# A change to a kernel

A Trainium2 kernel in raw Bass. Each change is traced through the code before it is run; then its result is given, and at the end why.

## The inputs

From the reference program:

~~~python
D_MODEL = 1024
BATCH = 1
SEQ = 256
DEPTH = 4
GRID_W = 64
CTX_LEN = 256
N_MIXERS = 3
Q_BLOCK = 128
ROPE_THETA = 10000.0
EPS = 1e-6
NEG_INF = -1e30
CONV_WIDTH = 3
N_MOD = 6
A_HEADS = 8
A_KV_HEADS = 2
A_HEAD_DIM = D_MODEL // A_HEADS
FILTER_BANDS = 16
FILTER_EMB_DIM = 1 + 2 * FILTER_BANDS
FILTER_WIDTH = 64
FILTER_SIN_FREQ = 1.0
DECAY_TARGET = 1e-2
DECAY_FAST_PCT = 0.3
DECAY_SLOW_PCT = 1.5
C_HEADS = 16
C_KV_HEADS = 2
C_HEAD_DIM = D_MODEL // C_HEADS
WINDOW = 128
D_FF = 2816
N_A = (DEPTH + 2) // 3
N_B = (DEPTH + 1) // 3
N_C = DEPTH // 3
kernel_name = "hybrid_interleaved_dit_ctx_prefix"
_drawn_inputs = setup_inputs
def setup_inputs(seed: int = 0) -> dict:
    key = jax.random.key(seed)
    ks = iter(jax.random.split(key, 40))
    def nrm(shape, scale=1.0):
        return jax.random.normal(next(ks), shape, jnp.float32) * scale
    d = D_MODEL
    a_cols = (A_HEADS + 2 * A_KV_HEADS) * A_HEAD_DIM
    c_cols = (C_HEADS + 2 * C_KV_HEADS) * C_HEAD_DIM
    return {
        'x': nrm((BATCH, SEQ, d)),
        'c': nrm((BATCH, d)),
        'ctx': nrm((BATCH, CTX_LEN, d)),
        'c_ctx': nrm((d,)),
        'mod_w': nrm((DEPTH, d, N_MOD * d), d ** -0.5),
        'mod_b': nrm((DEPTH, N_MOD * d), 0.02),
        'norm_g': 1.0 + nrm((DEPTH, 4, d), 0.05),
        'ffn_w_up': nrm((DEPTH, d, 2 * D_FF), d ** -0.5),
        'ffn_conv_w': nrm((DEPTH, CONV_WIDTH, D_FF), CONV_WIDTH ** -0.5),
        'ffn_conv_b': nrm((DEPTH, D_FF), 0.02),
        'ffn_w_down': nrm((DEPTH, D_FF, d), D_FF ** -0.5),
        'a_w_qkv': nrm((N_A, d, a_cols), d ** -0.5),
        'a_q_gain': 1.0 + nrm((N_A, A_HEAD_DIM), 0.05),
        'a_k_gain': 1.0 + nrm((N_A, A_HEAD_DIM), 0.05),
        'a_w_out': nrm((N_A, A_HEADS * A_HEAD_DIM, d), (A_HEADS * A_HEAD_DIM) ** -0.5),
        'b_w_in': nrm((N_B, d, 3 * d), d ** -0.5),
        'b_b_in': nrm((N_B, 3 * d), 0.02),
        'b_conv_w': nrm((N_B, CONV_WIDTH, 3 * d), CONV_WIDTH ** -0.5),
        'b_conv_b': nrm((N_B, 3 * d), 0.02),
        'b_f_w1': nrm((N_B, FILTER_EMB_DIM, FILTER_WIDTH), FILTER_EMB_DIM ** -0.5),
        'b_f_b1': nrm((N_B, FILTER_WIDTH), 0.1),
        'b_f_w2': nrm((N_B, FILTER_WIDTH, FILTER_WIDTH), FILTER_WIDTH ** -0.5),
        'b_f_b2': nrm((N_B, FILTER_WIDTH), 0.1),
        'b_f_w3': nrm((N_B, FILTER_WIDTH, FILTER_WIDTH), FILTER_WIDTH ** -0.5),
        'b_f_b3': nrm((N_B, FILTER_WIDTH), 0.1),
        'b_f_w4': nrm((N_B, FILTER_WIDTH, 2 * d), FILTER_WIDTH ** -0.5),
        'b_skip': nrm((N_B, d)),
        'b_w_out': nrm((N_B, d, d), d ** -0.5),
        'b_b_out': nrm((N_B, d), 0.02),
        'c_w_qkv': nrm((N_C, d, c_cols), d ** -0.5),
        'c_b_qkv': nrm((N_C, c_cols), 0.02),
        'c_sink': nrm((N_C, C_HEADS)),
        'c_w_out': nrm((N_C, C_HEADS * C_HEAD_DIM, d), (C_HEADS * C_HEAD_DIM) ** -0.5),
        'c_b_out': nrm((N_C, d), 0.02),
    }
def setup_inputs(seed=0):
    import zlib
    import numpy as np
    out = dict(_drawn_inputs(seed))
    spreads = {}
    factors = {'ffn_conv_b': 4.547,
     'a_q_gain': 4.871,
     'a_k_gain': 4.345,
     'b_b_in': 3.776,
     'b_conv_b': 4.085,
     'b_b_out': 23.629,
     'c_b_qkv': 4.864,
     'c_sink': 8.0,
     'c_b_out': 4.963}
    for name, (base, spread) in spreads.items():
        noise = np.random.default_rng([zlib.crc32(name.encode()), seed]).standard_normal(out[name].shape)
        drawn = base * np.exp(spread * noise) if base else spread * noise
        out[name] = jnp.asarray(drawn.astype(out[name].dtype))
    for name, factor in factors.items():
        out[name] = (out[name] * factor).astype(out[name].dtype)
    return out
~~~

## The kernel

This version passes the check below. Parts that the changes do not touch are left out, as marked.

~~~python
import math
from contextlib import ExitStack
import numpy as np
import concourse.bass as bass
from concourse import mybir
F32 = mybir.dt.float32
F32R = mybir.dt.float32r
ALU = mybir.AluOpType
ACT = mybir.ActivationFunctionType
AX = mybir.AxisListType
P = 128
D = 1024
KT = D // P
SEQ = 256
CTX = 256
TOK = SEQ + CTX
DEPTH = 4
GRID_W = 64
DFF = 2816
FM = DFF // P
EPS = 1e-6
TW = 256
HW = D // 2
A_HEADS, A_KV, A_DH = 8, 2, 128
C_HEADS, C_KV, C_DH = 16, 2, 64
FEMB, FW = 33, 64
NMOD = 6
# ... lines 28 to 37 stand in the diff
    ROW0[_name] = _n
    _n += _k
NPAR = -(-_n // P)
TILES = []
FIRST = {}
for _i in range(DEPTH):
# ... lines 44 to 131 left out
def build(nc, a, out):
    es = ExitStack()
    with es:
        def sem(name):
            return es.enter_context(nc.semaphore(name))
# ... lines 137 to 140 left out
        def place(name, shape, dt=F32, at=None):
# ... lines 142 to 147 left out
        H = place("h", [P, 4, D])
        U_AT = cur[0]
        UH = place("u_hi", [P, KT, TOK], F32R)
        UL = place("u_lo", [P, KT, TOK], F32R)
        UHF = place("gate_mlp", [P, KT, TOK], at=U_AT)
        ULF = place("u_raw", [P, KT, TOK], at=U_AT + 4 * KT * TOK)
# ... lines 154 to 157 left out
        W_AT = cur[0]
        RAW = place("w_raw", [P, 3, KT * TW])
        WL = place("w_lo", [P, 3, KT * TW], F32R, at=W_AT)
        WH = place("w_hi", [P, 3, KT * TW], F32R)
        SQ_AT = cur[0]
        SQ = place("squares", [P, 2, TOK])
        CV = place("conv", [P, 2, TOK])
        MR = place("mod_raw", [P, 2, 2, HW])
        MA_AT = cur[0]
        MA = [place("mod_acc0", [P, 2, HW]), place("mod_acc1", [P, 2, HW], at=SQ_AT)]
        par = place("par", [P, NPAR * P])
        ident_t = place("ident", [P, P + 3])
        ones = place("ones", [P, P])
        S2 = place("silu_c", [P, 2 * KT + 30])
        SEL = place("one_hot", [P, 32 + MB - 1])
# ... lines 173 to 180 left out
        coef = place("coef", [P, 2, 2, KT])
# ... lines 182 to 188 left out
        ident = ident_t[:, 0:P]
# ... lines 190 to 192 left out
        DIAG = CV[:, 1, :].rearrange("p (b t) -> p b t", b=4)
# ... lines 194 to 210 left out
        (QK, KD, VT, RT, RC, MROW, PT, PB) = region(
            ("qkv", [P, 12, TOK], 0), ("k_dup", [P, C_KV, TOK], None), ("v_tok", [P, 4, 2 * P], None),
            ("rope_tmp", [P, 2, TOK], None), ("rope_tab", [P, ROPE_COLS], None), ("mod_rows", [P, 2, TW], None),
            ("probs_t", [P, 4, 3, TOK], 4 * (20 * TOK + ROPE_COLS)), ("probs", [P, 6, TOK + 8], None))
        (PR,) = region(("par_rows", [P, NPAR, P], 4 * (26 * TOK + ROPE_COLS) + 16 * D))
# ... lines 216 to 220 left out
        YS, VX, IF = region(("y_spec", [P, 2, 4, 512], 4 * (16 * TOK + 5 * D + 12 * P)),
                            ("x1v_tok", [P, 2, 2, 512], None), ("idft", [P, 4, SEQ], None))
        MG = [None] * 4
        MG += region(*((f"mod_unit{s}", [P, KT, TW], 8 * D * (s - 4)) for s in range(4, 8)))
        MG += region(*((f"mod_unit{s}", [P, KT, TW], 4 * (20 * TOK + ROPE_COLS) + 8 * D * (s - 8)) for s in range(8, 11)))
        FA = place("f_act", [P, 2, SEQ], at=SQ_AT)
        FT = place("f_arg", [P, 2, SEQ], at=SQ_AT + 8 * SEQ)
        VC = place("v_conv", [P, 2, TOK], at=MA_AT)
# ... lines 229 to 234 left out
        modp = es.enter_context(nc.psum_tensor("modp", [P, 512], F32))
        hi2 = es.enter_context(nc.psum_tensor("hi2", [P, 2, 512], F32))
        bank = [lo4[:, 0, :], lo4[:, 1, :], lo4[:, 2, :], lo4[:, 3, :], stat[:, :], modp[:, :], hi2[:, 0, :], hi2[:, 1, :]]
        raw_in = [sem("raw_in0"), sem("raw_in1"), sem("raw_in2")]
        hi_ready, lo_ready, tile_done = sem("hi_ready"), sem("lo_ready"), sem("tile_done")
# ... lines 240 to 245 stand in the diff
        consts_set, par_turned, par_ready, silu_ready = (sem("consts_set"), sem("par_turned"), sem("par_ready"),
                                                         sem("silu_ready"))
        x_done, x_sq, x_base, x_root, x_t = (sem("x_done"), sem("x_sq"), sem("x_base"), sem("x_root"),
                                             sem("x_t"))
        b_hi, b_lo, two_set = sem("b_hi"), sem("b_lo"), sem("two_set")
        h_added, h_sq, h_rooted, diag_ready = sem("h_added"), sem("h_sq"), sem("h_rooted"), sem("diag_ready")
        u_turned, u_diff = sem("u_turned"), sem("u_diff")
        gr_turned, gr_rows, gs_out, g_in, b_in = (sem("gr_turned"), sem("gr_rows"), sem("gs_out"), sem("g_in"),
                                                  sem("b_in"))
        c_in = sem("c_in")
        uh_ready, u_ready = sem("uh_ready"), sem("u_ready")
        group_in = [None] * 4 + [sem(f"group_in{g}") for g in range(4, len(MG))]
        group_done, group_rows, group_cols = sem("group_done"), sem("group_rows"), sem("group_cols")
# ... lines 259 to 261 left out
        q_evac, q_sq, q_turned, q_root, q_cos, q_roped = (sem("q_evac"), sem("q_sq"), sem("q_turned"), sem("q_root"),
                                                          sem("q_cos"), sem("q_roped"))
        v_turned, v_ready = sem("v_turned"), sem("v_ready")
# ... lines 265 to 272 left out
        c_turned, c_vt, c_fwd, c_fly, c_prod, c_y = (sem("c_turned"), sem("c_vt"), sem("c_fwd"), sem("c_fly"),
                                                     sem("c_prod"), sem("c_y"))
        c_inv, c_gated, c_hi, c_lo = sem("c_inv"), sem("c_gated"), sem("c_hi"), sem("c_lo")
        dve_chain = sem("dve_chain")
# ... lines 277 to 279 left out
        ATT = [i for i in range(DEPTH) if KIND[i] != 1]
        EV = {i: 12 if KIND[i] == 0 else 10 for i in ATT}
        HEADS = {i: A_HEADS if KIND[i] == 0 else C_HEADS for i in ATT}
        KINDS = {i: 3 if NL[i] == TOK else 2 for i in ATT}
        STEP = {i: 1 if KIND[i] == 0 else 2 for i in ATT}
        HALVES = {i: [(g * STEP[i] + e, t) for g in range(HEADS[i] // STEP[i]) for t in range(KINDS[i])
# ... lines 286 to 292 stand in the diff
            return 10 * len([j for j in ATT if j < i])
        def norms_ahead(i):
            return 3 * len([j for j in ATT if j < i and KIND[j] == 0])
        PAIRS = []
        for i in range(DEPTH):
# ... lines 298 to 300 left out
        def released(q):
            ph, i, t = PAIRS[q]
            if ph == "in" and KIND[i] != 1:
                return q_evac, ahead(EV, i) + sum(len(cs) for cs in CH[i][:t + 1])
            if ph == "in":
                return z_evac, 2 * t + 2
            return (conv_done, i * FM + t + 2) if t % 2 == 0 else (mf_ready, i * FM + t + 1)
# ... lines 308 to 322 left out
        OV = [NL[k // 2] // SEQ for k in range(2 * DEPTH)]
        UV = [2 if k % 2 == 0 else OV[k] for k in range(2 * DEPTH)]
        U0 = [KT * sum(UV[:k]) for k in range(2 * DEPTH)]
        XN = [2 * v for v in OV]
        X0N = [sum(XN[:k]) for k in range(2 * DEPTH)]
        B0 = [2 * sum(UV[:k]) for k in range(2 * DEPTH)]
        GATES_AT = [16 * sum(OV[:k + 1]) for k in range(2 * DEPTH)]
        XTILES = [2 if k % 2 == 0 else 6 for k in range(2 * DEPTH)]
        XFIRST = [FIRST["down" if k % 2 else "out", k // 2] for k in range(2 * DEPTH)]
# ... lines 332 to 339 left out
        def x_ready(k, h, b):
            if b == XN[k] - 1:
                return tile_done, XFIRST[k] + XTILES[k] * (h + 1)
            return x_done, 2 * (X0N[k] - k) + h * (XN[k] - 1) + b + 1
        def x_count(k, h, b):
            return 2 * X0N[k] + h * XN[k] + b + 1
        def has_bias(k):
            return k % 2 == 0 and KIND[k // 2] > 0
        def mods_final(k):
# ... lines 349 to 356 stand in the diff
            e = 4 * (b % 2) + 2 * h
            return ULF[:, e:e + 2, b // 2 * SEQ:(b // 2 + 1) * SEQ]
# ... lines 359 to 376 left out
        UNITS = {t: list(range(4 * t, 4 * t + 4)) for t in range(2, 6)}
# ... lines 378 to 390 left out
        for n, ks in MODS.items():
            for x in ks:
                late = x == ks[-1] and n not in [f + 8 for f in XFIRST[1::2]]
                if late:
                    MID.setdefault(n + 2, []).append(x)
                else:
                    END.setdefault(n + 1, []).append(x)
        scratch = nc.dram_tensor("gates_scratch", (DEPTH, 4 * KT, P), F32, kind="Internal").ap()
# ... lines 399 to 408 stand in the diff
                name, j, r0, nr, c0, w = TILES[n]
                if n >= 3:
                    sp.wait_ge(tile_done, n - 2)
                src = a[name][j, r0 * P:(r0 + nr) * P, c0:c0 + w].rearrange("(k p) n -> p k n", p=P)
                sp.dma_start(RAW[:, n % 3, 0:nr * w].rearrange("p (k n) -> p k n", n=w),
                             src).then_inc(raw_in[n % 3], 16)
            def mod(k):
                layer, r = divmod(k, 2 * MB)
                if k >= MOD0 + 2:
                    sp.wait_ge(mod_step, 4 * (k - MOD0 - 1))
                src = a["mod_w"][layer, (r % 4) * 2 * P:(r % 4 + 1) * 2 * P, (r // 4) * HW:(r // 4 + 1) * HW]
                sp.dma_start(MR[:, k % 2, :, :], src.rearrange("(k p) n -> p k n", p=P)).then_inc(mod_in[k % 2], 16)
            def unit(r):
                if r >= 7:
                    sp.wait_ge(group_done, 1 if r == 7 else r - 3 if r < 11 else r - 2)
                s = unit_slot(r)[0]
                at = UNIT_COLS[r] * TW
                sp.dma_start(MG[s][:, :, :], a["mod_w"][0, :, at:at + TW].rearrange(
                    "(k p) n -> p k n", p=P)).then_inc(group_in[s], 16)
            for t in range(4):
# ... lines 429 to 436 stand in the diff
            sp.dma_start(sinkb[:, :], a["c_sink"].broadcast_to([P, C_HEADS])).then_inc(start_in, 16)
            for r in range(8, 11):
                unit(r)
            for n in range(NT):
                raw(n + 3)
# ... lines 442 to 454 left out
        def _(pe):
            mm = nc.tensor.matmul
# ... lines 457 to 479 left out
            def unit_rows(r):
                s, loaded = unit_slot(r)
                pe.wait_ge(group_in[s], loaded)
                if r > 0:
                    pe.wait_ge(group_rows, r)
                for k in range(KT):
                    j = 32 * (k % 4)
                    last = mm(modp[j:j + 32, TW:2 * TW], S2[:, 2 * k:2 * k + 32], MG[s][:, k, :], start=(k < 4), stop=(k >= 4))
                last.then_inc(group_done, 1)
                turning.append(r)
            def unit_cols():
                if not turning:
                    return
                r = turning.pop()
                pe.wait_ge(group_rows, r + 1)
                for cc in range(2):
                    c = 2 * UNIT_COLS[r] + cc
                    last = mm(modp[:, c:c + NMOD * KT + 1:NMOD * KT], MROW[:, r % 2, cc * P:(cc + 1) * P], pick,
                              start=True, stop=True)
                last.then_inc(group_cols, 1)
            def tile(n, q, N, hi, lo, first, last, kt0=0, arrive=None, s0=0, done=True, after=None, free=()):
# ... lines 501 to 508 left out
                l3 = WL[:, n % 3, 0:nr * w].rearrange("p (k n) -> p k n", n=w)
                for k in range(nr):
                    if arrive:
                        arrive(kt0 + k)
                    for m in range(w // P):
# ... lines 514 to 518 left out
                        ins = mm(o, l3[:, k, c], x, start=False, stop=(last and k == nr - 1))
# ... lines 520 to 524 left out
                    if n in UNITS and k % 2 == 1:
                        unit_cols()
                        unit_rows(UNITS[n][k // 2])
                if done:
# ... lines 529 to 534 stand in the diff
                    if k < 0:
                        return ()
                    last = (0, XN[k] - 1) if t == 0 else (1, XN[k] - 1)
                    return (x_sq, x_count(k, *last)), (x_t, x_count(k, *last))
                V = UV[sub]
                for v in range(V):
                    ts = [t for t in range(2) if v * SEQ < widths[t]]
                    for t in ts:
                            late = v == 0 and V > 1 and t == 1
                            tile(n + t, q + t, (v + 1) * SEQ, UH, UL, True, True, s0=v * SEQ,
                                 free=evacuated_out(t) if v == 0 else (),
                                 arrive=(lambda k, v=v: pe.wait_ge(*u_part(sub, v, k))) if t == ts[0] else None,
                                 after=(lambda k: u_turns(sub, 1, (6, 7)) if k == 2 else None) if late else None,
# ... lines 548 to 550 left out
            def u_turns(k, v, cs):
                pe.wait_ge(diag_ready, B0[k] + 2 * v + 2)
                for c in cs:
                    if v == 0 and k > 0 and c == 4:
                        pe.wait_ge(x_sq, x_count(k - 1, 0, 2 if XN[k - 1] > 2 else 1))
                        pe.wait_ge(x_t, x_count(k - 1, 0, 2 if XN[k - 1] > 2 else 1))
                    if v == 0 and k > 0 and c == 6 and XN[k - 1] > 2:
                        pe.wait_ge(x_sq, x_count(k - 1, 1, 2))
                        pe.wait_ge(x_t, x_count(k - 1, 1, 2))
                    if v == 1 and c == 0:
                        pe.wait_ge(*u_part(k, 0, KT - 1))
                    if v == 1 and c == 6:
# ... lines 563 to 571 stand in the diff
                def step(n, h, b, j, kt, first, last):
                    h3, l3 = [W[:, n % 3, 0:TILES[n][3] * HW].rearrange("p (k n) -> p k n", n=HW) for W in (WH, WL)]
                    o, s = x_bank(h, b), slice(b * P, (b + 1) * P)
                    mm(o, X[:, kt + j, s], h3[:, j, :], start=first, stop=False)
                    mm(o, X[:, kt + j, s], l3[:, j, :], start=False, stop=False)
                    return mm(o, Y[:, kt + j, s], h3[:, j, :], start=False, stop=last)
                def enter(h, b):
# ... lines 579 to 581 left out
                    elif b == 3:
                        pe.wait_ge(x_sq, x_count(k, 0, 3))
                        pe.wait_ge(x_t, x_count(k, 0, 3))
# ... lines 585 to 621 left out
                for b in range(NB):
                    if nt == 2:
                        enter(1, b)
                    for x in range(2):
                        if b == 0:
                            pe.wait_ge(lo_ready, n + x + 1)
                        nr, kt = TILES[n + x][3], kts[nt - 2 + x]
                        for j in range(nr):
                            ins = step(n + x, 1, b, j, kt, nt == 2 and not has_bias(k) and x + j == 0, x == 1 and j == nr - 1)
                        if b == NB - 1:
                            ins.then_inc(tile_done, 1)
                    finished(1, b, ins)
                    if b == 0:
                        for x in MID.get(n, []) + END.get(n, []) + MID.get(n + 1, []):
# ... lines 636 to 652 stand in the diff
                    pe.wait_ge(mod_final, r // 2)
                unit_rows(r)
# ... lines 655 to 660 stand in the diff
                    for e in range(2):
                        b = 2 * v + e
                        at = (c % 2) * SEQ + e * P
                        last = mm(start_slot(p, v)[:, at:at + P], H[:, b, c * P:(c + 1) * P], DIAG[:, b, :],
                                  start=True, stop=True)
                    last.then_inc(u_turned, 1)
            def start_part(p, n):
                if p == 0:
                    pe.wait_ge(lo_ready, n + 1)
                h3, l3 = [W[:, n, :].rearrange("p (k n) -> p k n", n=TW) for W in (WH, WL)]
                for k in (2 * p, 2 * p + 1):
                    if n == 0:
                        pe.wait_ge(*u_part(0, 1, k))
                    for m in range(2):
                        o, c = bank[2 * n + m], slice(m * P, (m + 1) * P)
                        mm(o, h3[:, k, c], UH[:, k, :], start=(k == 0), stop=False)
                        mm(o, h3[:, k, c], UL[:, k, :], start=False, stop=False)
                        last = mm(o, l3[:, k, c], UH[:, k, :], start=False, stop=(k == KT - 1))
# ... lines 679 to 691 stand in the diff
                start_turns(1, v)
                unit_cols()
            start_unit(5)
            unit_cols()
# ... lines 696 to 769 left out
            def attention(i, issued):
                G, A = ahead(NH, i), KIND[i] == 0
                KN, W = KINDS[i], STEP[i]
                part = HEADS[i] // 2
                def turn(x):
# ... lines 775 to 778 left out
                    elif x == 0:
                        pe.wait_ge(*released(PAIR0["in", i] + 4))
                    p = PB[:, x % 6, :]
                    for kt in range(4 if t < 2 else 2):
                        for b in range(1 if t < 2 else 2):
                            at = kt * (1 if t < 2 else 2) + b
                            src = kt * P if t < 2 else (CTX if A else CTX + 4) * b + kt * P
                            last = nc.tensor.transpose(t_bank(i, x)[:, at * P:(at + 1) * P], p[:, src:src + P], ident)
                    last.then_inc(p_turned, 1)
                def pv(g, piece):
                    heads = range(W * g, W * g + W)
# ... lines 790 to 796 stand in the diff
                    pe.wait_ge(p_evac, G + W * (KN * g + max(2, piece + 1)))
                    for u in range(2):
                        kt = 2 + u if piece == 2 else 2 * piece + u
                        for h in heads:
# ... lines 801 to 803 left out
                            if A:
                                last = mm(o_bank(i, g)[:, s], VT[:, kt, kv * P:(kv + 1) * P], src,
                                          start=(kt == 0 or piece == 2 and u == 0), stop=(kt == 3))
                            else:
                                e = C_DH * (h % 2)
                                last = mm(o_bank(i, g)[e:e + C_DH, s], VT[:, kt, kv * C_DH:(kv + 1) * C_DH], src,
# ... lines 810 to 909 left out
            for i in range(DEPTH):
                N = NL[i]
                n0, q0 = FIRST["in", i], PAIR0["in", i]
                if KIND[i] == 1:
# ... lines 914 to 916 left out
                    for t in range(2, 12):
                        tile(n0 + t, q0 + t, TOK, UH, UL, True, True,
                             after=(lambda k: turn_x1v(2) if k == 5 else None) if t == 11 else None)
# ... lines 920 to 928 left out
                else:
                    if i > 0:
                        first_tiles(n0, q0, 2 * i, (N, TOK))
                    issued = 0 if KIND[i] == 2 else 3 if i == 0 else 4
                    def after(k, i=i, t=0, issued=issued):
                        for j in TURN_AT[i].get(t, {}).get(k, []):
                            turn_q(i, j)
# ... lines 936 to 944 stand in the diff
                        issued += STEP[i]
                    for j in range(VCH[i]):
                        turn_v(i, j)
                    attention(i, issued)
                    arrive = lambda k, G=ahead(GROUPS, i): pe.wait_ge(ao_lo, G + k + 1)
                    free = lambda b, i=i: ((p_evac, ahead(NH, i) + NH[i]),) if b < 2 else ((ao_lo, ahead(GROUPS, i) + GROUPS[i] - 3 + b),)
                x_phase(2 * i, UH, UL, arrive, free)
                n0, q0 = FIRST["up", i], PAIR0["up", i]
# ... lines 953 to 955 left out
                x_phase(2 * i + 1, MH, ML, lambda k, b=i * FM: pe.wait_ge(ml_ready, b + k + 1),
                        lambda b, q=q0 + FM: (released(q - 2 + b // 2),))
        @block.scalar
        def _(act):
            f = nc.scalar.activation
            def hi(n):
                if n >= NT:
                    return
                words = TILES[n][3] * TILES[n][5]
                act.wait_ge(raw_in[n % 3], 16 * (n // 3 + 1))
                f(WH[:, n % 3, 0:words], RAW[:, n % 3, 0:words], ACT.Copy).then_inc(hi_ready, 1)
# ... lines 967 to 975 left out
            def h_square(k, b):
                if k:
                    act.wait_ge(h_added, X0N[k - 1] + b + 1)
                    dst = gated_row(k - 1, b)
                    src = row(H[:, b, :], 4)
                else:
# ... lines 982 to 984 left out
                    dst, src = XJ[:, :], H[:, b, :]
                f(dst, src, ACT.Square, accum_out=HSUM[:, b:b + 1]).then_inc(h_sq, 1)
            def h_root(k, b):
                act.wait_ge(h_sq, B0[k] + b + 1)
                f(R2[:, 0, b:b + 1], HSUM[:, b:b + 1], ACT.Sqrt, scale=1.0 / D, bias=eps[:, :]).then_inc(h_rooted, 1)
            def u_his(k, v):
                s, shift = slice(v * SEQ, (v + 1) * SEQ), 3 * KT * (k % 2)
# ... lines 992 to 998 stand in the diff
                f(GR[0:4 * KT, :], modp[0:4 * KT, 2 * P:3 * P], ACT.Copy).then_inc(gr_rows, 1)
            def x_phase(k):
                n0, nt, NB = XFIRST[k], XTILES[k], XN[k]
                for t in range(nt):
                    hi(n0 + t + 2)
# ... lines 1004 to 1028 left out
            def bias_hi(i):
                act.wait_ge(b_in, 16 * KIND[i])
                f(BS[:, :], (BH if KIND[i] == 1 else BA)[:, :], ACT.Copy).then_inc(b_hi, 1)
            def unit_row(r):
                act.wait_ge(group_done, r + 1)
# ... lines 1034 to 1043 stand in the diff
            for b in range(4):
                h_square(0, b)
                h_root(0, b)
            def start_his(p, v):
                act.wait_ge(mod_final, p + 1)
                act.wait_ge(u_turned, 4 * p + 2 * v + 2)
# ... lines 1050 to 1061 stand in the diff
            start_his(1, 0)
            start_his(1, 1)
            unit_row(5)
            unit_row(6)
            start_his(2, 0)
            unit_row(7)
            start_his(2, 1)
            start_his(3, 0)
            start_his(3, 1)
            def exps(i, x):
                G, A = ahead(NH, i), KIND[i] == 0
                h, t = HALVES[i][x]
                sl = small[:, x % 6, :, :]
                p = PB[:, x % 6, :]
                act.wait_ge(s_max, G + x + 1)
                if not A:
# ... lines 1078 to 1080 left out
                if t < 2:
                    if A:
                        src, dst, sc = s_bank(x), p[:, 0:TOK], q_scale[:, 0, 4 * h + t:4 * h + t + 1]
                    else:
                        src, dst, sc = p[:, 0:TOK + 1], p[:, 0:TOK + 1], -1.0
                    last = f(dst, src, ACT.Exp, scale=sc, bias=sl[:, 1, 0:1], accum_out=sl[:, 2, 0:1])
                else:
                    for b in range(2):
                        if A:
                            s = slice(b * CTX, (b + 1) * CTX)
                            src, dst, sc = s_bank(x)[:, s], p[:, s], q_scale[:, 0, 4 * h + 2 + b:4 * h + 3 + b]
# ... lines 1092 to 1096 left out
            def attention_in(i):
                n0, q0, A = FIRST["in", i], PAIR0["in", i], KIND[i] == 0
                def q_norm(r):
                    act.wait_ge(q_turned, turns_ahead(i) + TURNS[i].index(r) + 1)
                    if r == 7:
                        nb = NL[i] // P
                        f(q_scale[:, 0, :].rearrange("p (h b) -> p h b", b=4)[:, :, 0:nb],
                          bank[4][:, 0:4 * A_HEADS].rearrange("p (h b) -> p h b", b=4)[:, :, 0:nb], ACT.Sqrt,
                          scale=1.0 / A_DH, bias=eps[:, :]).then_inc(q_root, 1)
# ... lines 1106 to 1108 left out
                def evac(t):
                    b0 = 2 * ((q0 + t) % 2)
                    for m, c in enumerate(CH[i][t]):
                        if A and c < 10:
                            N = NL[i] if c < 8 else TOK
                            src = bank[b0 + m][:, 0:N]
                            j = TURNS[i].index(c)
                            if j >= 4:
                                act.wait_ge(q_turned, turns_ahead(i) + j - 3)
                            f(q_square(j)[:, 0:N], src, ACT.Square)
# ... lines 1119 to 1125 stand in the diff
                    for k in range(KT):
                        for j in TURN_AT[i].get(t, {}).get(k, []):
                            if A and TURNS[i][j] >= 7:
                                q_norm(TURNS[i][j])
                        if n0 + t in UNITS and k % 2 == 1:
# ... lines 1131 to 1146 left out
            def attention(i):
                G, GG = ahead(NH, i), ahead(GROUPS, i)
                KN, W = KINDS[i], STEP[i]
# ... lines 1150 to 1269 left out
        def _(dve):
# ... lines 1271 to 1276 left out
            def lo(n):
                if n >= NT:
                    return
                words = TILES[n][3] * TILES[n][5]
                dve.wait_ge(hi_ready, n + 1)
                tt(WL[:, n % 3, 0:words], RAW[:, n % 3, 0:words], WH[:, n % 3, 0:words].bitcast(F32),
                   ALU.subtract).then_inc(lo_ready, 1)
# ... lines 1284 to 1360 left out
            def o_base(k):
                NB = XN[k]
                dve.wait_ge(x_sq, x_count(k, 0, NB - 1))
                ts(SB[:, 0:NB], SS[:, 0, 0:NB], 1.0 / D, EPS, ALU.mult, ALU.add).then_inc(x_base, 1)
            def residual(k, b):
                dve.wait_ge(x_root, X0N[k] + b + 1)
                link(nc.vector.reciprocal(R1[:, 1, b:b + 1], R1[:, 0, b:b + 1]))
                dve.wait_ge(x_t, x_count(k, 1, b))
                x = row(H[:, b, :], 4)
                stt(x, gated_row(k, b), R1[:, 1, b:b + 1], x, ALU.mult, ALU.add).then_inc(h_added, 1)
            def diagonal(k, b):
                dve.wait_ge(h_rooted, B0[k] + b + 1)
                link(nc.vector.reciprocal(R2[:, 1, b:b + 1], R2[:, 0, b:b + 1]))
                ts(DIAG[:, b, :], ident, R2[:, 1, b:b + 1], None, ALU.mult).then_inc(diag_ready, 1)
            def u_los(k, v):
# ... lines 1376 to 1382 stand in the diff
                    if c + 1 < KT:
                        difference(c + 1)
                    dve.wait_ge(u_diff, n + c + 1)
                    ts(UL[:, c, s], ULF[:, c, s], modv[:, v, shift + c:shift + c + 1], None, ALU.add).then_inc(u_ready, 1)
            def x_phase(k):
                n0, nt, NB = XFIRST[k], XTILES[k], XN[k]
# ... lines 1389 to 1425 left out
            nc.vector.memset(two_f[0:1, :], 1.0)
            nc.vector.memset(two_f[P // 2:P // 2 + 1, :], 1.0).then_inc(two_set, 1)
# ... lines 1428 to 1443 stand in the diff
            def rope(i, j):
                r = TURNS[i][j]
# ... lines 1446 to 1476 left out
            def attention(i):
                G, GG, A = ahead(NH, i), ahead(GROUPS, i), KIND[i] == 0
                KN, W = KINDS[i], STEP[i]
# ... lines 1480 to 1651 left out
            for i in range(DEPTH):
# ... lines 1653 to 1661 left out
                V = N // SEQ
                def halves(x):
                    return x[:, 0:N].rearrange("p (v t) -> p v t", v=V)
                for s in range(FM // 2):
# ... lines 1666 to 1681 left out
                    for m in range(2):
                        c = 2 * s + m
                        dve.wait_ge(tile_done, n0 + 2 * s + 2)
                        dve.wait_ge(silu_done, i * FM + c + 1)
                        tt(CV[:, m, 0:N], CV[:, m, 0:N], bank[2 * ((q0 + 2 * s + 1) % 2) + m][:, 0:N],
                           ALU.mult).then_inc(mf_ready, 1)
                    for k in mods_at(n0 + 2 * s + 1):
                        mod(k)
                x_phase(2 * i + 1)
# ... lines 1691 to 1697 stand in the diff
                    pool.dma_start(scratch[k // 2], GR[0:4 * KT, :]).then_inc(gs_out, 16)
                    pool.wait_ge(gs_out, 8 * k + 16)
                for v in range(OV[k]):
# ... lines 1701 to 1712 left out
            def sinks(i):
                G = ahead(NH, i)
# ... lines 1715 to 1753 left out
            for i in range(DEPTH):
# ... lines 1755 to 1771 left out
                for c in range(FM):
                    pool.wait_ge(mh_ready, i * FM + c + 1)
# ... lines 1774 to 1796 stand in the diff
def QCOS(i, j):
    return (sum(10 if KIND[k] == 0 else 8 for k in range(i) if KIND[k] != 1)
            + sum(KIND[i] == 0 or r < 8 for r in TURNS[i][:j]))
_INS = ["x", "c", "ctx", "c_ctx", "mod_w", "mod_b", "norm_g", "ffn_w_up", "ffn_conv_w", "ffn_conv_b", "ffn_w_down",
        "a_w_qkv", "a_q_gain", "a_k_gain", "a_w_out", "b_w_in", "b_b_in", "b_conv_w", "b_conv_b", "b_f_w1", "b_f_b1",
# ... lines 1802 to 1816 left out
~~~

## The check

Each version is built for the chip and then run in the instruction-level simulator with its race detector on. The run must end, and the outputs must be finite and agree with the reference within bounds. A version can fail by a data race, a semaphore race, a deadlock, NaN or inf, wrong values, a read of memory that it has not written, or a refusal by the build. The simulator fills memory that was never written with NaN and refuses most reads of bytes that still belong to an earlier tile. The race detector takes semaphore waits and drains, with what follows from them, as order. Queue order serves between TensorE's matmuls and transposes, except in the row-tile case below; on another engine it does not order a compute instruction's write after an earlier compute instruction's read, whatever the distance. It also counts as data races, when nothing orders them, two engines on one PSUM bank and 32-partition quadrant, reads included; two matmuls from different row tiles of one tiling mode into one bank and quadrant; and two Pool instructions in which different Q7 cores both read or both write the same 16 partitions, the cores being counted from each operand's start partition. A wait on an engine's compute instruction covers its earlier compute instructions. Most reads of SBUF or PSUM bytes last written under another tensor's name are refused, padding included.

## Change 1, to the kernel above

~~~diff
--- before.py
+++ after.py
@@ -28,10 +28,10 @@
 MB = NMOD * D // TW
 NFREQ = 2 * SEQ
 KIND = [i % 3 for i in range(DEPTH)]
-ROWS = [("norm_g", DEPTH * 4 * KT), ("ffn_conv_w", DEPTH * 3 * FM), ("ffn_conv_b", DEPTH * FM),
-        ("mod_b", DEPTH * NMOD * KT), ("c", KT), ("c_ctx", KT), ("a_q_gain", 2), ("a_k_gain", 2),
-        ("b_b_in", 3 * KT), ("b_conv_w", 9 * KT), ("b_conv_b", 3 * KT), ("b_b_out", KT),
-        ("c_b_qkv", 10), ("c_b_out", KT)]
+ROWS = [("norm_g", DEPTH * 4 * KT), ("mod_b", DEPTH * NMOD * KT), ("c", KT), ("c_ctx", KT), ("b_b_in", 3 * KT),
+        ("b_conv_b", 3 * KT), ("ffn_conv_w", DEPTH * 3 * FM), ("ffn_conv_b", DEPTH * FM), ("a_q_gain", 2), ("a_k_gain", 2),
+        ("b_conv_w", 9 * KT), ("c_b_qkv", 10)]
+EARLY = 3
 ROW0 = {}
 _n = 0
 for _name, _k in ROWS:
@@ -240,6 +240,7 @@
         mod_in = [sem("mod_in0"), sem("mod_in1")]
         mod_step, mod_reduced, mod_final = sem("mod_step"), sem("mod_reduced"), sem("mod_final")
         mod_rows, mod_cols = sem("mod_rows"), sem("mod_cols")
+        rows_late = sem("rows_late")
         rows_in, rows_clear, const_in, x_in, tab_in = (sem("rows_in"), sem("rows_clear"), sem("const_in"),
                                                        sem("x_in"), sem("tab_in"))
         start_in = sem("start_in")
@@ -286,7 +287,7 @@
                       for e in range(STEP[i])] for i in ATT}
         NH = {i: len(HALVES[i]) for i in ATT}
         GROUPS = {i: HEADS[i] // STEP[i] for i in ATT}
-        VCH = {i: 2 if KIND[i] == 0 else 1 for i in ATT}
+        VCH = {i: 0 if KIND[i] == 0 else 1 for i in ATT}
         def ahead(per, i):
             return sum(per[j] for j in ATT if j < i)
         def turns_ahead(i):
@@ -349,8 +350,9 @@
             return k // 2 + 5
         def start_slot(p, v):
             return bank[(4, 6, 7)[(2 * p + v) % 3]]
-        def u_slot(v, c):
-            return bank[(4, 6, 2 if v == 0 else 7, 7 if v == 0 else 4)[c // 2]][:, (c % 2) * SEQ:(c % 2 + 1) * SEQ]
+        def u_slot(k, v, c):
+            banks = (3, 7, 2, 4) if k and XN[k - 1] == 2 else (4, 6, 2, 7) if v == 0 else (4, 6, 7, 4)
+            return bank[banks[c // 2]][:, (c % 2) * SEQ:(c % 2 + 1) * SEQ]
         def gated(k, b, h):
             if k % 2 == 0:
                 return TO[:, b, 2 * h:2 * h + 2, :]
@@ -399,10 +401,6 @@
         block = es.enter_context(nc.Block())
         @block.sync
         def _(sp):
-            sp.dma_start(ident_t[:, :], a["k_ident"]).then_inc(const_in, 16)
-            sp.wait_ge(rows_clear, 1)
-            for dst, src in row_loads(a, PR)[0::2]:
-                sp.dma_start(dst, src).then_inc(rows_in, 16)
             def raw(n):
                 if n >= NT:
                     return
@@ -429,8 +427,8 @@
                 src = a["x"] if t < 2 else a["ctx"]
                 sp.dma_start(H[:, t, :], src[0, (t % 2) * P:(t % 2) * P + P, :]).then_inc(x_in if t < 2 else c_in, 16)
             for r in range(8):
-                if r in (2, 3):
-                    raw(r - 2)
+                if r in (0, 3):
+                    raw(r // 3)
                 unit(r)
             raw(2)
             sp.dma_start(RC[:, 0:2 * SEQ + P], a["k_rope_a"]).then_inc(start_in, 16)
@@ -529,6 +527,24 @@
                     ins.then_inc(tile_done, 1)
                     for x in END.get(n, []):
                         reduce_mod(x)
+            def value_tile(n, q, after):
+                b0 = 2 * (q % 2)
+                pe.wait_ge(*released(q - 2))
+                pe.wait_ge(lo_ready, n + 1)
+                h3, l3 = [W[:, n % 3, :].rearrange("p (k n) -> p k n", n=TW) for W in (WH, WL)]
+                for b in range(4):
+                    o, t = bank[b0 + b // 2][:, (b % 2) * TW:(b % 2 + 1) * TW], slice(b * P, (b + 1) * P)
+                    for k in range(KT):
+                        mm(o, UH[:, k, t], h3[:, k, :], start=(k == 0), stop=False)
+                        mm(o, UH[:, k, t], l3[:, k, :], start=False, stop=False)
+                        last = mm(o, UL[:, k, t], h3[:, k, :], start=False, stop=(k == KT - 1))
+                        step = (b * KT + k) // 4
+                        if k % 4 == 3:
+                            after(step)
+                            if n in UNITS and step % 2 == 1:
+                                unit_cols()
+                                unit_rows(UNITS[n][step // 2])
+                last.then_inc(tile_done, 1)
             def first_tiles(n, q, sub, widths):
                 def evacuated_out(t):
                     k = sub - 1
@@ -563,9 +579,19 @@
                         pe.wait_ge(*u_part(k, 1, 1))
                     for e in range(2):
                         b = 2 * v + e
-                        last = mm(u_slot(v, c)[:, e * P:(e + 1) * P], H[:, b, c * P:(c + 1) * P], DIAG[:, b, :],
+                        last = mm(u_slot(k, v, c)[:, e * P:(e + 1) * P], H[:, b, c * P:(c + 1) * P], DIAG[:, b, :],
                                   start=True, stop=True)
                     last.then_inc(u_turned, 1)
+            def block_turns(k):
+                pe.wait_ge(x_sq, x_count(k - 1, 1, 0))
+                pe.wait_ge(x_t, x_count(k - 1, 1, 0))
+                for b in range(2):
+                    pe.wait_ge(diag_ready, B0[k] + b + 1)
+                    for c in range(KT):
+                        ins = mm(u_slot(k, 0, c)[:, b * P:(b + 1) * P], H[:, b, c * P:(c + 1) * P], DIAG[:, b, :],
+                                 start=True, stop=True)
+                        if b == 1:
+                            ins.then_inc(u_turned, 1)
             def x_phase(k, X, Y, arrive, free):
                 n0, nt, NB = XFIRST[k], XTILES[k], XN[k]
                 kts = [sum(TILES[n0 + t][3] for t in range(x)) for x in range(nt)]
@@ -636,17 +662,26 @@
                             reduce_mod(x)
                     if b == 0 and k % 2 and k // 2 + 1 < DEPTH:
                         turn_mod(k // 2 + 1)
-                    if b == NB // 2 and k + 1 < 2 * DEPTH:
+                    if b == 1 and NB == 2 and k + 1 < 2 * DEPTH:
+                        block_turns(k + 1)
+                    elif b == NB // 2 and k + 1 < 2 * DEPTH:
                         u_turns(k + 1, 0, range(KT))
                         if k % 2:
                             turn_gates(k // 2 + 1)
             pe.wait_ge(const_in, 16)
-            pe.wait_ge(rows_in, 16 * N_ROW_DMAS)
-            for t in range(NPAR):
-                last = nc.tensor.transpose(bank[6 + t // 4][:, (t % 4) * P:(t % 4 + 1) * P], PR[:, t, :], ident)
-            last.then_inc(par_turned, 1)
+            def turn_rows(ts):
+                for t in ts:
+                    last = nc.tensor.transpose(bank[6 if t < EARLY else 7][:, (t if t < EARLY else t - EARLY) * P:][:, 0:P],
+                                               PR[:, t, :], ident)
+                last.then_inc(par_turned, 1)
+            def idle_products(n):
+                for _ in range(n):
+                    mm(bank[3][:, 0:P], ident, PR[:, 0, :], start=True, stop=True)
+            pe.wait_ge(rows_in, 16 * N_ROW_DMAS[0])
+            turn_rows(range(EARLY))
+            idle_products(12)
             pe.wait_ge(consts_set, 1)
-            pe.wait_ge(par_ready, 2)
+            pe.wait_ge(par_ready, 1)
             pe.wait_ge(silu_ready, 1)
             def start_unit(r):
                 if r % 2 == 0 and r > 0:
@@ -655,6 +690,8 @@
             def start_turns(p, v):
                 if p == 0:
                     pe.wait_ge(diag_ready, 2 * v + 2)
+                if 2 * p + v == 2:
+                    pe.wait_ge(par_ready, 2)
                 if 2 * p + v >= 3:
                     pe.wait_ge(u_ready, 2 * (2 * p + v - 2))
                 for c in (2 * p, 2 * p + 1):
@@ -679,13 +716,15 @@
                 if p == 3:
                     last.then_inc(tile_done, 1)
             for r in range(2):
+                start_turns(0, r)
                 start_unit(r)
                 unit_cols()
-            start_turns(0, 0)
-            start_turns(0, 1)
+            idle_products(6)
             start_unit(2)
             start_part(0, 0)
             unit_cols()
+            pe.wait_ge(rows_late, 16 * N_ROW_DMAS[1])
+            turn_rows(range(EARLY, NPAR))
             start_part(0, 1)
             for v in range(2):
                 start_unit(3 + v)
@@ -790,7 +829,8 @@
                     s = slice(SEQ, TOK) if piece == 2 else slice(0, SEQ)
                     if piece == 0:
                         if g == 0:
-                            pe.wait_ge(v_ready, ahead(VCH, i) + VCH[i])
+                            if not A:
+                                pe.wait_ge(v_ready, ahead(VCH, i) + VCH[i])
                             pe.wait_ge(*released(PAIR0["in", i] + 5))
                         if g >= 2:
                             pe.wait_ge(ao_lo, ahead(GROUPS, i) + g - 1)
@@ -936,9 +976,11 @@
                         if t == 5 and k == 6:
                             for x in range(issued):
                                 scores(i, [x])
-                    for t in range(2, 6):
+                    for t in range(2, 6 if KIND[i] else 5):
                         tile(n0 + t, q0 + t, TOK if t == 5 else N, UH, UL, True, True,
                              after=lambda k, t=t, after=after: after(k, t=t))
+                    if KIND[i] == 0:
+                        value_tile(n0 + 5, q0 + 5, lambda k, after=after: after(k, t=5))
                     unit_cols()
                     while issued < 4 and i > 0:
                         scores(i, range(issued, issued + STEP[i]))
@@ -992,7 +1034,7 @@
                 act.wait_ge(mod_final, mods_final(k))
                 for c in range(KT):
                     act.wait_ge(u_turned, U0[k] + KT * v + (c | 1) + 1)
-                    f(UH[:, c, s], u_slot(v, c), ACT.Identity, scale=coef[:, v, k % 2, c:c + 1],
+                    f(UH[:, c, s], u_slot(k, v, c), ACT.Identity, scale=coef[:, v, k % 2, c:c + 1],
                       bias=modv[:, v, shift + c:shift + c + 1]).then_inc(uh_ready, 1)
             def gate_rows(i):
                 act.wait_ge(gr_turned, i + 1)
@@ -1034,10 +1076,10 @@
                 if r >= 2:
                     act.wait_ge(group_cols, r - 1)
                 f(MROW[:, r % 2, :], modp[:, TW:2 * TW], ACT.Copy).then_inc(group_rows, 1)
-            act.wait_ge(rows_clear, 1)
-            for dst, src in row_loads(a, PR)[1::2]:
+            act.dma_start(ident_t[:, :], a["k_ident"]).then_inc(const_in, 16)
+            for dst, src in row_loads(a, PR)[0]:
                 act.dma_start(dst, src).then_inc(rows_in, 16)
-            act.wait_ge(par_ready, 2)
+            act.wait_ge(par_ready, 1)
             act.wait_ge(consts_set, 1)
             f(S2[:, 0:2 * KT:2], col("c", 0, KT), ACT.Silu)
             f(S2[:, 1:2 * KT:2], col("c_ctx", 0, KT), ACT.Silu).then_inc(silu_ready, 1)
@@ -1050,12 +1092,13 @@
                 for c in (2 * p, 2 * p + 1):
                     f(UH[:, c, v * SEQ:(v + 1) * SEQ], start_slot(p, v)[:, (c % 2) * SEQ:(c % 2 + 1) * SEQ], ACT.Identity,
                       scale=coef[:, v, 0, c:c + 1], bias=modv[:, v, c:c + 1]).then_inc(uh_ready, 1)
+            hi(0)
             unit_row(0)
             unit_row(1)
-            hi(0)
             start_his(0, 0)
             start_his(0, 1)
             hi(1)
+            act.wait_ge(par_ready, 2)
             unit_row(2)
             unit_row(3)
             unit_row(4)
@@ -1119,7 +1162,8 @@
                             gain = col("a_q_gain" if c < 8 else "a_k_gain", i // 3)
                             f(QK[:, c, 0:N], src, ACT.Copy, scale=gain).then_inc(q_evac, 1)
                         elif A:
-                            f(QK[:, c, :], bank[b0 + m], ACT.Copy).then_inc(q_evac, 1)
+                            f(VT[:, 2 * m:2 * m + 2, :], bank[b0 + m].rearrange("p (b d) -> p b d", b=2),
+                              ACT.Copy).then_inc(q_evac, 1)
                         else:
                             f(QK[:, c, :], bank[b0 + m], ACT.Identity, bias=col("c_b_qkv", c)).then_inc(q_evac, 1)
                 for t in range(6):
@@ -1376,7 +1420,7 @@
                 s, shift, n = slice(v * SEQ, (v + 1) * SEQ), 3 * KT * (k % 2), U0[k] + KT * v
                 def difference(c):
                     dve.wait_ge(uh_ready, n + (c | 1) + 1)
-                    stt(ULF[:, c, s], u_slot(v, c), coef[:, v, k % 2, c:c + 1], UH[:, c, s].bitcast(F32), ALU.mult,
+                    stt(ULF[:, c, s], u_slot(k, v, c), coef[:, v, k % 2, c:c + 1], UH[:, c, s].bitcast(F32), ALU.mult,
                         ALU.subtract).then_inc(u_diff, 1)
                 difference(0)
                 for c in range(KT):
@@ -1428,16 +1472,18 @@
             dve.wait_ge(two_set, 2)
             nc.vector.tensor_copy(TWO[:, :], two_f[:, :])
             dve.wait_ge(par_turned, 1)
-            nc.vector.tensor_copy(par[:, 0:512], bank[6])
-            nc.vector.tensor_copy(par[:, 512:NPAR * P], bank[7][:, 0:NPAR * P - 512]).then_inc(par_ready, 2)
+            nc.vector.tensor_copy(par[:, 0:EARLY * P], bank[6][:, 0:EARLY * P]).then_inc(par_ready, 1)
             dve.wait_ge(silu_ready, 1)
-            dve.wait_ge(par_ready, 2)
+            dve.wait_ge(par_ready, 1)
             for b in range(4):
                 diagonal(0, b)
+            lo(0)
             start_mod(0)
-            lo(0)
             start_los(0)
             lo(1)
+            dve.wait_ge(par_turned, 2)
+            nc.vector.tensor_copy(par[:, EARLY * P:NPAR * P], bank[7][:, 0:(NPAR - EARLY) * P]).then_inc(par_ready, 1)
+            dve.wait_ge(par_ready, 2)
             for p in range(1, 4):
                 start_mod(p)
                 start_los(p)
@@ -1691,7 +1737,10 @@
         @block.gpsimd
         def _(pool):
             tt = nc.gpsimd.tensor_tensor
-            nc.gpsimd.memset(PR[:, :, :], 0.0).then_inc(rows_clear, 1)
+            nc.gpsimd.memset(PR[:, NPAR - 1, :], 0.0).then_inc(rows_clear, 1)
+            pool.wait_ge(rows_clear, 1)
+            for dst, src in row_loads(a, PR)[1]:
+                pool.dma_start(dst, src).then_inc(rows_late, 16)
             def load_gates(k):
                 if k % 2 == 0:
                     pool.wait_ge(gr_rows, k // 2 + 1)
@@ -1774,23 +1823,26 @@
                     tt(ML[:, c, 0:N], CV[:, c % 2, 0:N], MH[:, c, 0:N].bitcast(F32), ALU.subtract).then_inc(ml_ready, 1)
                 pool.wait_ge(tile_done, FIRST["down", i])
                 load_gates(2 * i + 1)
-def row_loads(a, rows):
-    loads = []
+def row_parts():
     for name, k in ROWS:
-        src = a[name]
-        flat = src.rearrange({1: "(r q) -> r q", 2: "a (r q) -> (a r) q",
-                              3: "a b (r q) -> (a b r) q"}[len(src.shape)], q=P)
         r = 0
         while r < k:
             g = ROW0[name] + r
             m = min(k - r, P - g % P)
-            loads.append((rows[g % P:g % P + m, g // P, :], flat[r:r + m, :]))
+            yield name, r, g, m
             r += m
+def row_loads(a, rows):
+    loads = [], []
+    for name, r, g, m in row_parts():
+        src = a[name]
+        flat = src.rearrange({1: "(r q) -> r q", 2: "a (r q) -> (a r) q",
+                              3: "a b (r q) -> (a b r) q"}[len(src.shape)], q=P)
+        loads[g // P >= EARLY].append((rows[g % P:g % P + m, g // P, :], flat[r:r + m, :]))
     return loads
 SLAB_AT = 8320
 MOD0 = 48
 ROPE_COLS = 2 * SEQ + 5 * P + 2 * TOK
-N_ROW_DMAS = sum((ROW0[name] + k - 1) // P - ROW0[name] // P + 1 for name, k in ROWS)
+N_ROW_DMAS = [sum((g // P >= EARLY) == late for name, r, g, m in row_parts()) for late in (False, True)]
 TAB_AT = {1: 16 * 14, 2: 16 * 16, 3: 16 * 17}
 def QSUM(i):
     return 5 if i else 4
~~~

### Trace

1. Hunks in order.
- ROWS reordered, `b_b_out` and `c_b_out` dropped, `EARLY = 3`.
- New semaphore `rows_late`.
- `VCH` becomes 0 for kind 0.
- `u_slot(k, v, c)` gets its own bank list where `XN[k - 1] == 2`.
- SP loses the identity and row loads; `raw(0)` and `raw(1)` move to r = 0 and r = 3.
- PE gains `value_tile`, `block_turns`, a split `turn_rows` and `idle_products`. Its opening sequence changes: `start_turns(0, r)` moves into the unit loop, and the late `turn_rows` follows a `unit_cols()`.
- `start_turns` waits `par_ready` 2 at slot 2; the `v_ready` wait becomes conditional.
- ACT now loads the identity and early rows, waits `par_ready` 1, moves `hi(0)` up, waits `par_ready` 2 after `hi(1)`, and evacuates values into VT.
- DVE copies `par` in two halves, each adding 1 to `par_ready`.
- Pool clears only the last PR tile and issues the late loads.
- `row_loads` and `N_ROW_DMAS` become pairs.

2. Do the rows split at a tile edge? Early: norm_g 128, mod_b 192, c 8, c_ctx 8, b_b_in 24, b_conv_b 24, which sum to 384 = 3 × 128. Late: 264 + 88 + 2 + 2 + 72 + 10 = 438. The total is 822, so NPAR is 7 and four late tiles fill bank 7 exactly (512 columns). Tile 6 begins at row 768 and holds 54 rows. Its other rows come from `memset(PR[:, NPAR - 1, :], 0.0)`, and `pool.wait_ge(rows_clear, 1)` orders the loads after it. Tiles 0 to 5 are covered fully by loads. Uses of the dropped names in unprinted lines cannot be checked; `BH` and `BA` arrive by `b_in`.

3. Is PR clear of its neighbours? Slots 8 to 10 start at 4·(20·TOK + ROPE_COLS) and take 24·1024 bytes. PR starts 4·6·512 + 16·1024 = 28·1024 bytes after the same base. It does not overlap them. The late DMAs write tiles 3 to 6, while the idle products read tile 0, which `rows_in` covers.

4. Do the idle products harm bank 3? They are PE writes with start=True. `start_part(·, 1)` opens bank 3 later with `start=(k == 0)`, on the same engine. No printed startup reader touches bank 3 before that.

5. Bank 6 holds the early transposes until the DVE copies them and raises `par_ready` to 1. PE waits `par_ready` 1 before `start_turns(0, 1)`, which uses bank 6. Bank 7 takes the late transposes, and `start_turns(1, 0)`, with 2p+v = 2, waits `par_ready` 2 before rewriting bank 7. The bank hazards are closed.

6. Startup on ACT, in order: identity and row DMAs, wait `par_ready` 1, SiLU, squares and roots, `hi(0)`, `unit_row(0)`, `unit_row(1)`, `start_his(0, 0)`, `start_his(0, 1)`, `hi(1)`, `act.wait_ge(par_ready, 2)`, `unit_row(2)`. The third `group_rows` increment therefore stands behind `par_ready` 2.

7. Startup on PE: early `turn_rows` brings `par_turned` to 1. The r = 0 trip runs `start_turns(0, 0)`, `start_unit(0)` and `unit_cols()`, which waits `group_rows` 1. The r = 1 trip does the same and waits `group_rows` 2. ACT supplies both from `unit_row(0)` and `unit_row(1)`. Then come the idle products and `start_unit(2)`, which waits `mod_final` 1 and then `group_rows` 2, and does `turning.append(2)`. `start_part(0, 0)` needs `lo_ready` 1 and the first u parts. The DVE gives these from `lo(0)`, `start_mod(0)` and `start_los(0)`; ACT gives its share from `start_his(0, ·)`. All of that is reachable.

8. Next on PE is `unit_cols()`. `turning` holds 2, so `r = turning.pop()` gives 2 and `pe.wait_ge(group_rows, r + 1)` asks for 3. Only after this do `pe.wait_ge(rows_late, ...)` and `turn_rows(range(EARLY, NPAR))` come, and that call makes `par_turned` 2.

9. What does the DVE do meanwhile? After `lo(1)` (satisfied, since ACT issues `hi(1)` before its wait) it stands at `dve.wait_ge(par_turned, 2)`. Only the copy after that wait raises `par_ready` from 1 to 2; the first copy's increment is 1.

10. Question: can any of the three advance? PE waits for `group_rows` 3, which comes from ACT's `unit_row(2)`. ACT waits for `par_ready` 2, which comes from the DVE's second copy. The DVE waits for `par_turned` 2, which comes from PE's second `turn_rows`. That call stands behind PE's own wait. Each `turn_rows` call increments once (`last.then_inc(par_turned, 1)`), so the early call cannot supply 2. `unit_row` adds one to `group_rows` per call, and only two calls precede ACT's wait. Engine streams are in order for waits, so the cycle is closed. The reorder window that the Trainium skill gives TensorE covers only pulling LDWEIGHTS ahead, which does not carry a transpose past this wait.

11. Could `turning` be empty at that call? The two loop trips pop what they push, and `start_unit(2)` calls `unit_rows(r)`, whose last line appends. Nothing between pops: `start_part` has no `unit_cols`. The wait is emitted. Its absence in the earlier code is consistent: `par_ready` reached 2 before any unit.

12. Remaining places, briefly. `value_tile` puts token block b in bank b0 + b//2, columns (b%2)·256. The evacuation reads that bank as two blocks of 256 into `VT[:, 2 * m:2 * m + 2, :]`, which matches. Order to the `pv` products comes from `released(PAIR0["in", i] + 5)`, whose `q_evac` count includes chunks 10 and 11. The `block_turns` banks 3, 7, 2, 4 apply only behind a two-block phase, and its neighbours are partly left out. That part is never reached.

13. Could anything fail sooner? The first data readers are served: `par` tiles 0 to 2 are written before `col` reads c and c_ctx, and mod_b and norm_g are early too. The matmul operands added are SBUF sources with PSUM outputs, at most 256 columns. No build refusal shows. The three-engine cycle through `group_rows`, `par_ready` and `par_turned` is certain on every schedule, so the forecast is that the run stops during startup in a deadlock.

Verdict before the run: it deadlocks (chance of passing: 3 in 100).

### Result

The version deadlocked.

~~~text
DeadlockException: Deadlock detected!
simulate(): machine quiescent with 51 timeline(s) still parked — deadlock:
  core 0 I-12667: parked on SemWait { wait: SyncWait { sync_type: semaphore, id: 122, ant_name: Some("par_ready"), wait_mode: sem_ge_imm, wait_value: Some(2), wait_reg: None }, receive_overhead_ns: 4 }
  core 0 I-148: parked on SemWait { wait: SyncWait { sync_type: semaphore, id: 153, ant_name: Some("group_done"), wait_mode: sem_ge_imm, wait_value: Some(5), wait_reg: None }, receive_overhead_ns: 0 }
  core 0 I-15270: parked on SemWait { wait: SyncWait { sync_type: semaphore, id: 121, ant_name: Some("par_turned"), wait_mode: sem_ge_imm, wait_value: Some(2), wait_reg: None }, receive_overhead_ns: 7 }
  core 0 I-19695: parked on SemWait { wait: SyncWait { sync_type: semaphore, id: 166, ant_name: Some("q_turned"), wait_mode: sem_ge_imm, wait_value: Some(1), wait_reg: None }, receive_overhead_ns: 35 }
[cut]
~~~

## Trying a fix

Step 10 found this cycle: `par_ready` 2 in I-12667 is ACT's wait, `par_turned` 2 in I-15270 the DVE's. I-148 is SP's `unit(8)`, starved at `group_done` 5. PE's `group_rows` 3 falls where the message is cut. ACT must run `unit_row(2)` before waiting.

~~~diff
--- before.py
+++ after.py
@@ -1099,6 +1099,6 @@
             start_his(0, 1)
             hi(1)
+            unit_row(2)
             act.wait_ge(par_ready, 2)
-            unit_row(2)
             unit_row(3)
             unit_row(4)
~~~

`unit_row(2)` needs only `group_done` 3 and `group_cols` 1, both raised before PE's blocked `unit_cols()`. PE then reaches the late `turn_rows`, and the DVE raises `par_ready` to 2. `unit_row(2)` reads no `par` column, and the wait still precedes ACT's late-row reads. The main risk is a fault the deadlock hid, in `value_tile` or in the banks of `block_turns`, whose neighbours are left out. Chance of passing: 83 in 100.

The patched version passed the check.

The pass confirms that running `unit_row(2)` before the wait opens the circle; the patched version was not run on a chip. The patch cures the fault and keeps the whole change. "ACT must run `unit_row(2)` before waiting" is too strong: moving PE's `rows_late` wait and late `turn_rows` ahead of that `unit_cols()` would open the circle too (not run). `value_tile` and `block_turns` passed with the rest, but neither was tested alone.

## Why change 1 failed

The rule comes from the code: a wait holds back what follows it in its engine's stream, including what another engine needs to meet that wait. Before the change, a single transposing pass led to the full `par_ready` count before any unit, so the same `unit_cols()` was harmless. The Trainium skill's page on hangs lists unsatisfiable semaphore waits as a cause, so a chip would hang too (not run).

The trace in hindsight. Steps 8 to 10 decided it and hold. Two side remarks are false. Step 1 says that `raw(0)` and `raw(1)` move, but `raw(1)` was at r = 3 before; only `raw(0)` moves. Step 11 speaks of the wait's absence in the earlier code, but that code has the same `unit_cols()` after `start_part(0, 0)`, with the same wait; only the cycle was absent. Neither touches the verdict. Step 7's progress through `start_mod(0)` rested on left-out lines; the parked waits agree with it. Step 12's `q_evac` count rested on the left-out `CH`, and `block_turns` was only skimmed. The deadlocked run reached neither. The patched version keeps both, so its pass settles them for the check but not for a chip.

To carry over. When one setup stage is split in two and a wait for its second half is added to an engine's stream, follow what the second half's producer itself waits for, and see whether the waiting engine must supply it further down its own stream.
